# A change to a kernel

A Trainium2 kernel in Tile. Each change is traced through the code before it is run; then its result is given, and at the end why.

## The inputs

From the reference program:

~~~python
D_MODEL = 1024
BATCH = 1
SEQ = 2048
DEPTH = 1
CHUNK = 64
D_MIX = D_MODEL
HEAD_DIM = 64
SB_HEADS = D_MIX // 2 // HEAD_DIM
SB_WIDTH = SB_HEADS * HEAD_DIM
SC_GROUPS = D_MIX // 4 // HEAD_DIM
SC_WIDTH = SC_GROUPS * HEAD_DIM
SG_HEADS = D_MIX // 4 // HEAD_DIM
SG_WIDTH = SG_HEADS * HEAD_DIM
SB_BLOCK = 128
SC_KERNEL = 3
SG_CHUNK = 128
D_FF = 4 * D_MODEL
PROJ_WIDTH = 3 * SB_WIDTH + 3 * SC_WIDTH + 2 * SG_WIDTH
N_MOD = 6
EPS = 1e-6
kernel_name = "hybrid_sb_conv_gmlp_adaln_trunk"
_drawn_inputs = setup_inputs
def setup_inputs(seed: int = 0) -> dict:
    key = jax.random.key(seed)
    ks = jax.random.split(key, 16)
    f32 = jnp.float32
    L = DEPTH
    x = jax.random.normal(ks[0], (BATCH, SEQ, D_MODEL), f32)
    c = jax.random.normal(ks[1], (BATCH, D_MODEL), f32)
    ada_w = jax.random.normal(ks[2], (L, D_MODEL, N_MOD * D_MODEL), f32) * D_MODEL ** -0.5
    ada_b = jax.random.normal(ks[3], (L, N_MOD * D_MODEL), f32) * 0.02
    norm_mix_g = 1.0 + 0.02 * jax.random.normal(ks[4], (L, D_MODEL), f32)
    norm_mlp_g = 1.0 + 0.02 * jax.random.normal(ks[5], (L, D_MODEL), f32)
    w_in = jax.random.normal(ks[6], (L, D_MODEL, PROJ_WIDTH), f32) * D_MODEL ** -0.5
    conv_w = jax.random.normal(ks[7], (L, SC_KERNEL, SC_WIDTH), f32) * SC_KERNEL ** -0.5
    conv_b = jax.random.normal(ks[8], (L, SC_WIDTH), f32) * 0.02
    gmlp_norm_g = 1.0 + 0.02 * jax.random.normal(ks[9], (L, SG_WIDTH), f32)
    spatial_w = jax.random.normal(ks[10], (L, SG_HEADS, SG_CHUNK, SG_CHUNK), f32) * SG_CHUNK ** -0.5
    spatial_b = 1.0 + 0.1 * jax.random.normal(ks[11], (L, SG_HEADS, SG_CHUNK), f32)
    w_out = jax.random.normal(ks[12], (L, D_MIX, D_MODEL), f32) * D_MIX ** -0.5
    mlp_w1 = jax.random.normal(ks[13], (L, D_MODEL, D_FF), f32) * D_MODEL ** -0.5
    mlp_w2 = jax.random.normal(ks[14], (L, D_FF, D_MODEL), f32) * D_FF ** -0.5
    final_norm_g = 1.0 + 0.02 * jax.random.normal(ks[15], (D_MODEL,), f32)
    return {"x": x, "c": c, "ada_w": ada_w, "ada_b": ada_b,
            "norm_mix_g": norm_mix_g, "norm_mlp_g": norm_mlp_g, "w_in": w_in,
            "conv_w": conv_w, "conv_b": conv_b, "gmlp_norm_g": gmlp_norm_g,
            "spatial_w": spatial_w, "spatial_b": spatial_b, "w_out": w_out,
            "mlp_w1": mlp_w1, "mlp_w2": mlp_w2, "final_norm_g": final_norm_g}
def setup_inputs(seed=0):
    import zlib
    import numpy as np
    out = dict(_drawn_inputs(seed))
    spreads = {}
    factors = {'norm_mix_g': 3.079,
     'norm_mlp_g': 13.314,
     'conv_b': 38.488,
     'gmlp_norm_g': 60.015,
     'spatial_b': 10.259,
     'final_norm_g': 7.772}
    for name, (base, spread) in spreads.items():
        noise = np.random.default_rng([zlib.crc32(name.encode()), seed]).standard_normal(out[name].shape)
        drawn = base * np.exp(spread * noise) if base else spread * noise
        out[name] = __import__('jax').numpy.asarray(drawn.astype(out[name].dtype))
    for name, factor in factors.items():
        out[name] = (out[name] * factor).astype(out[name].dtype)
    return out
~~~

## The kernel

This version passes the check below. Parts that the changes do not touch are left out, as marked.

~~~python
from contextlib import ExitStack, nullcontext
import concourse.bass as bass
import concourse.tile as tile
from concourse import mybir
from concourse.bass import ds
from concourse.masks import make_identity
from concourse._compat import with_exitstack
F32 = mybir.dt.float32
F32R = mybir.dt.float32r
BF16 = mybir.dt.bfloat16
I32 = mybir.dt.int32
AF = mybir.ActivationFunctionType
ALU = mybir.AluOpType
AX = mybir.AxisListType
PSUM = bass.MemoryType.PSUM
DRAM = bass.MemoryType.DRAM
P = 128
D = 1024
S = 2048
KT = D // P
HALF = S // 2
G = 512
NG = HALF // G
UC = 256
H = 8
HD = 64
DFF = 4 * D
EPS = 1e-6
NEG = -1.0e38
STICK_GONE = 110.0
GELU_K = 1.5957691216057308
GELU_C = 0.044715
class Background:
    def __init__(self):
        self.queue, self.active, self.slow = [], [], []
    def tick(self):
        for lane in (self.active, self.slow[:1]):
            for gen in list(lane):
                if next(gen, self) is self:
                    (self.active if lane is self.active else self.slow).remove(gen)
        if self.queue:
            gen = self.queue.pop(0)
            if next(gen, self) is not self:
                self.active.append(gen)
    def now(self, gen):
        self.active.append(gen)
        return gen
    def finish(self, gen):
        for _ in gen:
            pass
        if gen in self.active:
            self.active.remove(gen)
    def drain(self):
        while self.queue or self.active:
            self.tick()
    def start(self, left):
        while len(self.queue) > left:
            gen = self.queue.pop(0)
            if next(gen, self) is not self:
                self.active.append(gen)
    def finish_all(self, gens):
        for gen in gens:
            if gen in self.queue:
                self.queue.remove(gen)
            self.finish(gen)
@with_exitstack
def trunk(ctx: ExitStack, tc: tile.TileContext, x, c, ada_w, ada_b, norm_mix_g, norm_mlp_g,
# ... lines 68 to 70 left out
    V, A, T, GP = nc.vector, nc.scalar, nc.tensor, nc.gpsimd
    load, store = nc.sync.dma_start, nc.gpsimd.dma_start
    x2 = x[0]
# ... lines 74 to 76 left out
    dram = ctx.enter_context(tc.tile_pool(name="dram", bufs=1, space=DRAM))
    const = ctx.enter_context(tc.tile_pool(name="const", bufs=1))
    hp = ctx.enter_context(tc.tile_pool(name="hp", bufs=1))
    wp = ctx.enter_context(tc.tile_pool(name="wp", bufs=2))
    lp = ctx.enter_context(tc.tile_pool(name="lp", bufs=6))
    ep = ctx.enter_context(tc.tile_pool(name="ep", bufs=5))
    sp = ctx.enter_context(tc.tile_pool(name="sp", bufs=4))
    pp = ctx.enter_context(tc.tile_pool(name="pp", bufs=4, space=PSUM))
    bg = Background()
    ident = const.tile([P, P], F32, name="ident")
    make_identity(nc, ident)
    cols = const.tile([P, 32], F32, name="cols")
    SH_M, SC_M, SH_F, SC_F = (cols[:, 8 * j:8 * j + 8] for j in range(4))
    def etile(name="e", dt=F32, shape=(P, G)):
        return ep.tile(list(shape), dt, name=name, tag="e")
    def landing(name="ld", shape=(P, 2 * G)):
        return lp.tile(list(shape), F32, name=name, tag="ld")
    def bank(name, n=G):
        return pp.tile([P, n], F32, name=name, tag="pp")
    def split(hi, lo, src, eng=None):
        if eng is A:
            A.copy(hi, src)
        else:
            V.tensor_copy(hi, src)
        V.tensor_tensor(lo, src, hi.bitcast(F32), ALU.subtract)
    class Unit:
        def __init__(self, pieces, n, gain=None):
            self.pieces, self.n, self.gain, self.raw, self.w = pieces, n, gain, None, None
        def fetch(self):
            if self.raw is None:
                self.raw = []
                for j in range(2):
                    raw = landing("raw")
                    for src, dst in self.pieces(j, raw):
                        load(out=dst, in_=src)
                    self.raw.append(raw)
        def ready(self):
            if self.w is None:
                self.fetch()
                w = wp.tile([P, 2, KT * UC], F32R, name="w", tag="w")
                for j in range(2):
                    sl = slice(j * KT * UC // 2, (j + 1) * KT * UC // 2)
                    if self.gain is not None:
                        V.tensor_tensor(self.raw[j], self.raw[j], self.gain, ALU.mult)
                    split(w[:, 0, sl], w[:, 1, sl], self.raw[j], A)
                self.w = w.rearrange("p s (k n) -> p s k n", n=self.n)
            return self.w
    def unit_cols(wd, *starts):
        width = UC // len(starts)
        def pieces(j, raw):
            r = raw.rearrange("p (k n) -> p k n", n=UC)
            for b, c0 in enumerate(starts):
                yield (wd[j * 512:(j + 1) * 512, c0:c0 + width].rearrange("(k p) n -> p k n", p=P),
                       r[:, :, b * width:(b + 1) * width])
        return Unit(pieces, UC)
    def unit_rows(wd, r0):
        def pieces(j, raw):
            yield wd[r0 + j * P:r0 + (j + 1) * P, :], raw
        return Unit(pieces, D)
    class Stream:
        def __init__(self, units):
            self.units, self.at = units, 0
        def done(self, unit):
            n = self.units.index(unit) + 2
            if n < len(self.units):
                self.units[n].ready()
        def last_group(self, unit):
            n = self.units.index(unit) + 2
            if n < len(self.units):
                self.units[n].fetch()
    PASSES = ((0, 0), (0, 1), (1, 0))
    def rstd_of(ss, n, scale):
        v = sp.tile([P, 4], F32, name="v", tag="v")[:, :n]
        r = sp.tile([P, 4], F32, name="r", tag="r")[:, :n]
        t = sp.tile([P, 4], F32, name="t", tag="t")[:, :n]
        V.tensor_scalar(v, ss, scale, EPS, ALU.mult, ALU.add)
        A.activation(r, v, AF.Ln)
        A.activation(r, r, AF.Exp, scale=-0.5)
        V.tensor_tensor(t, r, r, ALU.mult)
        V.tensor_tensor(t, t, v, ALU.mult)
        V.tensor_scalar(t, t, -0.5, 1.5, ALU.mult, ALU.add)
        V.tensor_tensor(r, r, t, ALU.mult)
        return r
    def sum_squares(dst, src):
        junk = sp.tile([P, D], BF16, name="junk", tag="junk", bufs=1)
        A.activation(junk[:, :src.shape[-1]], src, AF.Square, accum_out=dst)
    hT = [None] * NG
    def hT_slots(g):
        return [hp.tile([P, 2, G], F32R, name=f"h{g}_{k}", tag=f"h{g}_{k}") for k in range(KT)]
    def norm_T(src, g, sc, sh):
        xs = []
        ss = sp.tile([P, 4], F32, name="ss", tag="ss")
        for tb in range(4):
            t = landing("x")
            load(out=t, in_=src(tb))
            sum_squares(ss[:, tb:tb + 1], t)
            xs.append(t)
        r = rstd_of(ss, 4, 1.0 / D)
        for tb in range(4):
            V.tensor_scalar_mul(xs[tb], xs[tb], r[:, tb:tb + 1])
        yield
        slots = hT_slots(g)
        for k in range(KT):
            pt = bank("pt")
            for tb in range(4):
                T.transpose(pt[:, tb * P:(tb + 1) * P], xs[tb][:, k * P:(k + 1) * P], ident)
            f = etile("hf")
            A.activation(f, pt, AF.Identity, bias=sh[:, k:k + 1], scale=sc[:, k:k + 1])
            split(slots[k][:, 0], slots[k][:, 1], f, A)
            if k % 2:
                yield
        hT[g] = slots
    def cat_T(half, g):
        t0 = half * HALF + g * G
        slots = hT_slots(g)
        for k in range(0, KT, 2):
            t = landing("ct", (P, 2, G))
            if k < 4:
                load(out=t, in_=cat_a[half][k * P:(k + 2) * P, g * G:(g + 1) * G].rearrange(
                    "(k p) t -> p k t", p=P))
            else:
                for b in range(2):
                    load(out=t[:, b], in_=cat_b[k - 4 + b][half][:, g * G:(g + 1) * G])
            for b in range(2):
                split(slots[k + b][:, 0], slots[k + b][:, 1], t[:, b], A)
            yield
        hT[g] = slots
    def feat_major(ps, w, c0, hT):
        n = 0
        for k in range(KT):
            for a, b in PASSES:
                T.matmul(ps, lhsT=w[:, a, k, c0:c0 + P], rhs=hT[k][:, b], start=n == 0,
                         stop=n == 3 * KT - 1)
                n += 1
    def tok_major(ps, w, hT, tb):
        n = 0
        for k in range(KT):
            for a, b in PASSES:
                T.matmul(ps, lhsT=hT[k][:, a, tb * P:(tb + 1) * P], rhs=w[:, b, k, :],
                         start=n == 0, stop=n == 3 * KT - 1)
                n += 1
    def gelu(dst, ps, n):
        t = etile("gt")[:, :n]
        A.activation(t, ps, AF.Square, scale=GELU_C ** 0.5)
        V.scalar_tensor_tensor(t, t, 1.0, ps, ALU.add, ALU.mult)
        V.tensor_scalar_max(t, t, -25.0)
        A.activation(t, t, AF.Exp, scale=-GELU_K)
        A.activation(t, t, AF.Ln, bias=1.0)
        A.activation(t, t, AF.Exp, scale=-1.0)
        V.tensor_tensor(dst, t, ps, ALU.mult)
    qs = [dram.tile([H, 2, HD, HALF], F32, name=f"qs{hf}") for hf in range(2)]
    ks = [dram.tile([H, P, HALF], F32, name=f"ks{hf}") for hf in range(2)]
    vs = [dram.tile([H, HALF // P, P, P], F32, name=f"vs{hf}") for hf in range(2)]
    cs = [dram.tile([H, P, HALF // P], F32, name=f"cs{hf}") for hf in range(2)]
    cat_a = [dram.tile([H * HD, HALF], F32, name=f"cat_a{hf}") for hf in range(2)]
    cat_b = [[dram.tile([P, HALF], F32, name=f"cat_{k}_{hf}") for hf in range(2)] for k in range(4)]
    x1d = [dram.tile([G, D], F32, name=f"x1_{g}") for g in range(S // G)]
    with ExitStack() as ph:
        ac = ph.enter_context(tc.tile_pool(name="ac", bufs=1, reuse_waits="tile"))
        pl = ph.enter_context(tc.tile_pool(name="pl", bufs=1, reuse_waits="tile"))
        pz = ph.enter_context(tc.tile_pool(name="pz", bufs=2, space=PSUM, reuse_waits="tile"))
        pw = ph.enter_context(tc.tile_pool(name="pw", bufs=1, space=PSUM, reuse_waits="tile"))
        first = norm_T(lambda tb: x2[tb * P:(tb + 1) * P, :], 0, SC_M, SH_M)
        next(first)
        rows = etile("rows")[:, :P]
        V.memset(rows, 0.0)
        r0 = {}
        at = 0
        for nm, src in (("c", c[0].rearrange("(a n) -> a n", n=P)),
                        ("b", ada_b[0].rearrange("(a n) -> a n", n=P)),
                        ("gx", norm_mix_g[0].rearrange("(a n) -> a n", n=P)),
                        ("gl", norm_mlp_g[0].rearrange("(a n) -> a n", n=P)),
                        ("cw", conv_w[0].rearrange("t (a n) -> (t a) n", n=P)),
                        ("cb", conv_b[0].rearrange("(a n) -> a n", n=P))):
            n = src.shape[0]
            nc.scalar.dma_start(out=rows[at:at + n], in_=src)
            r0[nm] = at
            at += n
        par = const.tile([P, P], F32, name="par")
        pt = bank("ptr", P)
        T.transpose(pt, rows, ident)
        V.tensor_copy(par, pt)
        def pcol(nm, j, n=1):
            return par[:, r0[nm] + j:r0[nm] + j + n]
        cact = const.tile([P, KT], F32, name="cact")
        cden = const.tile([P, KT], F32, name="cden")
        A.activation(cden, pcol("c", 0, 8), AF.Exp, scale=-1.0)
        V.tensor_scalar_add(cden, cden, 1.0)
        V.reciprocal(cden, cden)
        V.tensor_tensor(cact, cden, pcol("c", 0, 8), ALU.mult)
        ones = const.tile([P, P], F32, name="ones")
        V.memset(ones, 1.0)
        def mod_sum(s, n0):
            for k in range(0, KT, 2):
                a = landing("aw", (P, 2, G))
                load(out=a, in_=ada_w[0, k * P:(k + 2) * P, n0:n0 + G].rearrange(
                    "(k p) n -> p k n", p=P))
                for b in range(2):
                    if k + b == 0:
                        V.tensor_scalar_mul(s, a[:, 0], cact[:, 0:1])
                    else:
                        V.scalar_tensor_tensor(s, a[:, b], cact[:, k + b:k + b + 1], s,
                                               ALU.mult, ALU.add)
                yield
        def mod_cols(dst, part, gain=None):
            for j in range(2):
                s = sp.tile([P, G], F32, name="msum", tag="msum", bufs=1)
                yield from mod_sum(s, part * D + j * G)
                ps = bank("pm", 4)
                for b in range(4):
                    T.matmul(ps[:, b:b + 1], lhsT=s[:, b * P:(b + 1) * P], rhs=ones[:, 0:1],
                             start=True, stop=True)
                o = dst[:, 4 * j:4 * j + 4]
                V.tensor_tensor(o, ps, pcol("b", part * 8 + 4 * j, 4), ALU.add)
                if gain:
                    V.scalar_tensor_tensor(o, o, 1.0, pcol(gain, 4 * j, 4), ALU.add, ALU.mult)
                yield
        def mod_rows(dst, part):
            load(out=dst, in_=ada_b[0:1, part * D:(part + 1) * D].partition_broadcast(P))
            for j in range(2):
                s = sp.tile([P, G], F32, name="msum", tag="msum", bufs=1)
                yield from mod_sum(s, part * D + j * G)
                ps = bank("pm")
                T.matmul(ps, lhsT=ones, rhs=s, start=True, stop=True)
                V.tensor_tensor(dst[:, j * G:(j + 1) * G], ps, dst[:, j * G:(j + 1) * G], ALU.add)
                yield
        identb = ac.tile([P, P], BF16, name="identb")
        mask = ac.tile([P, 256], BF16, name="mask")
        swT = ac.tile([P, 2, 4 * P], F32R, name="swT")
        sbias = ac.tile([P, 2, P], F32, name="sbias")
        gsg = ac.tile([P, UC], F32, name="gsg")
        def mixer_constants():
            V.tensor_copy(identb, ident)
            m32 = etile("m32")[:, :256]
            GP.memset(m32, 0.0)
            GP.affine_select(out=m32[:, P:], in_=m32[:, P:], pattern=[[-1, P]],
                             compare_op=ALU.is_gt, fill=NEG, base=0, channel_multiplier=1)
            GP.memset(m32[:, 0:P], NEG)
            V.tensor_copy(mask, m32)
            sw = etile("sw")
            swh = sw.rearrange("t (h s) -> t h s", h=4)
            load(out=swh, in_=spatial_w[0].rearrange("h t s -> t h s"))
            V.memset(swh[0:64, :, 64:P], 0.0)
            pt = bank("pts")
            for h in range(4):
                T.transpose(pt[:, h * P:(h + 1) * P], sw[:, h * P:(h + 1) * P], ident)
            split(swT[:, 0], swT[:, 1], pt, A)
            for h in range(4):
                o = (h % 2) * HD
                load(out=sbias[o:o + HD, h // 2, :],
                     in_=spatial_b[0, h:h + 1, :].partition_broadcast(HD))
            load(out=gsg, in_=gmlp_norm_g[0:1, :].partition_broadcast(P))
        gm_bc = ac.tile([P, D], F32, name="gm_bc")
        carry = ac.tile([P, 2, H, HALF // P], F32, name="carry")
        uhalo = [ac.tile([P, 2], F32, name=f"uhalo{p}") for p in range(2)]
        for t in uhalo:
            V.memset(t, 0.0)
        def weights(e, z, lo, init, save):
            A.activation(e, z, AF.Abs)
            A.activation(e, e, AF.Exp, scale=-1.0)
            A.activation(e, e, AF.Ln, bias=1.0)
            V.scalar_tensor_tensor(e, z, 0.0, e, ALU.max, ALU.add)
            for a, b in lo:
                r = e[:, a:b][:, ::-1]
                V.tensor_tensor_scan(r, r, r, init, ALU.add, ALU.bypass)
            V.tensor_copy(save, e.rearrange("p (b k) -> p b k", b=len(lo))[:, :, 0])
            V.tensor_tensor(e, z, e, ALU.subtract)
            A.activation(e, e, AF.Exp)
        def attention(half, pair, j, gl, qp, qq, kk, vv, a_sb):
            h = 2 * pair + j
            ib = 4 * gl + 2 * qp
            first = half == 0 and ib == 0
            z = pz.tile([P, G], F32, name="z", tag="z")
            last = None
            for b in range(2):
                o = (2 * qp + b) * P
                c0 = 256 * b if first and b == 0 else 256 * b + P
                zb = z[:, b * 256:(b + 1) * 256]
                with tc.issue_after(last.ins) if last is not None else nullcontext():
                    T.matmul(zb, lhsT=qq[:, 0, o:o + P], rhs=kk[:, o:o + 256], start=True, stop=False)
                    T.matmul(zb, lhsT=qq[:, 1, o:o + P], rhs=kk[:, o:o + 256], start=False, stop=False)
                    last = T.matmul(z[:, c0:(b + 1) * 256], lhsT=identb, rhs=mask[:, c0 - 256 * b:256],
                                    start=False, stop=True)
            e = etile()
            weights(e, z, ((0, 256), (256, G)), 0.0, carry[:, half, h, ib:ib + 2])
            yield
            yield
            wt = pw.tile([P, G], F32, name="wt", tag="wt")
            for m in range(4):
                T.transpose(wt[:, m * P:(m + 1) * P], e[:, m * P:(m + 1) * P], ident)
            wT = pl.tile([P, 2, G], F32R, name="wT", tag="wT")
            split(wT[:, 0], wT[:, 1], wt, A)
            yield
            av = pw.tile([P, 256], F32, name="av", tag="av")
# ... lines 371 to 380 left out
            lo = pl.tile([HD, 256], F32, name="avlo", tag="avlo")
# ... lines 382 to 385 left out
        class QK:
            def __init__(self, half, pair, vu):
                self.half, self.pair, self.vu, self.prev = half, pair, vu, [None, None]
            def __call__(self, gl, w):
# ... lines 390 to 395 left out
                for j in range(2):
                    own = slice(j * HD, (j + 1) * HD)
                    oth = slice(HD - j * HD, P - j * HD)
                    qq = pl.tile([P, 2, G], F32R, name="qq", tag="qq", bufs=3)
# ... lines 400 to 409 left out
                a_sb = pl.tile([P, G], F32, name="a_sb", tag="a_sb", bufs=2)
                tasks = []
                for j in range(2):
                    own = slice(j * HD, (j + 1) * HD)
                    oth = slice(HD - j * HD, P - j * HD)
                    kk = pl.tile([P, P + G], F32R, name="kk", tag="kk", bufs=3)
# ... lines 416 to 432 left out
        class VUnit:
            def __init__(self, half, hv, before):
                self.half, self.hv, self.before = half, hv, before
                self.blks, self.readers = {}, []
            def __call__(self, gl, w):
                half, hv = self.half, self.hv
                hs = slice(hv * 4, hv * 4 + 4)
                def tile_():
                    return pl.tile([P, 4, P], F32R, name="vt", tag="vt", bufs=9)
# ... lines 442 to 445 left out
                for tb in range(4):
                    if gl == 0 and tb == 3:
                        bg.finish_all(self.before.readers if self.before else ())
                    ps = bank("pv", UC)
                    tok_major(ps, w, hT[gl], tb)
                    vt = tile_()
                    pr = ps.rearrange("p (h d) -> p h d", h=4)
                    A.copy(vt[:, :, 0:HD], pr)
                    V.tensor_tensor(vt[:, :, HD:P], pr, vt[:, :, 0:HD].bitcast(F32), ALU.subtract)
                    store(out=vs[half][hs, 4 * gl + tb].rearrange("h p d -> p h d"),
                          in_=vt.bitcast(F32))
                    self.blks[4 * gl + tb] = vt
                    if tb % 2:
                        bg.tick()
        class Conv:
            def __init__(self, half):
                self.half, self.c, self.y = half, {}, {}
            def unit(self, *parts):
                def run(gl, w):
                    for n, (what, ct) in enumerate(parts):
                        ps = bank("pc")
                        feat_major(ps, w, n * P, hT[gl])
                        getattr(self, what)(ps, gl, ct)
                        bg.tick()
                return run
            def take_c(self, ps, gl, ct):
                t = pl.tile([P, G], F32, name="cch", tag="f", bufs=4)
                A.copy(t, ps)
                self.c[ct, gl] = t
            def take_h(self, ps, gl, ct):
                u = etile("u", F32, (P, G + 2))
                V.tensor_copy(u[:, 0:2], uhalo[ct])
                V.tensor_tensor(u[:, 2:], ps, self.c[ct, gl], ALU.mult)
                V.tensor_copy(uhalo[ct], u[:, G:G + 2])
                y = pl.tile([P, G], F32, name="y", tag="f", bufs=4)
                V.tensor_scalar(y, u[:, 2:], pcol("cw", 4 + ct), pcol("cb", ct), ALU.mult, ALU.add)
                V.scalar_tensor_tensor(y, u[:, 1:G + 1], pcol("cw", 2 + ct), y, ALU.mult, ALU.add)
                V.scalar_tensor_tensor(y, u[:, 0:G], pcol("cw", ct), y, ALU.mult, ALU.add)
                self.y[ct, gl] = y
            def take_b(self, ps, gl, ct):
                y = self.y[ct, gl]
                V.tensor_tensor(y, ps, y, ALU.mult)
                store(out=cat_b[ct][self.half][:, gl * G:(gl + 1) * G], in_=y)
        class Gate:
            def __init__(self, half):
                self.half, self.gu = half, {}
            def take_u(self, gl, w):
                for ct in range(2):
                    ps = bank("pu")
                    feat_major(ps, w, ct * P, hT[gl])
                    t = pl.tile([P, G], F32, name="gu", tag="f", bufs=4)
                    gelu(t, ps, G)
                    self.gu[ct, gl] = t
                    bg.tick()
            def take_v(self, gl, w):
                for tb in range(4):
                    ps = bank("pvs", UC)
                    tok_major(ps, w, hT[gl], tb)
                    vg = etile("vg")[:, :UC]
                    gelu(vg, ps, UC)
                    ss = sp.tile([P, 1], F32, name="ssv", tag="ssv")
                    sum_squares(ss, vg)
                    r = rstd_of(ss, 1, 1.0 / UC)
                    V.scalar_tensor_tensor(vg, vg, r[:, 0:1], gsg, ALU.mult, ALU.mult)
                    vn = pl.tile([P, 2, UC], F32R, name="vn", tag="vn", bufs=2)
                    split(vn[:, 0], vn[:, 1], vg)
                    bg.now(self.mix(gl, tb, vn))
                    if tb % 2:
                        bg.tick()
            def mix(self, gl, tb, vn):
                yield
                for pr in range(2):
                    pm = pz.tile([P, UC], F32, name="pmix", tag="z")
                    for n, (a, b) in enumerate(PASSES):
                        T.matmul(pm, lhsT=vn[:, a, pr * P:(pr + 1) * P],
                                 rhs=swT[:, b, pr * UC:(pr + 1) * UC], start=n == 0, stop=n == 2)
                    gt = self.gu[pr, gl][:, tb * P:(tb + 1) * P]
                    m = etile("mx")[:, :P]
                    for hh in range(2):
                        rr = slice(hh * HD, (hh + 1) * HD)
                        V.tensor_tensor(m[rr], pm[rr, hh * P:(hh + 1) * P], sbias[rr, pr, :], ALU.add)
                    V.tensor_tensor(gt, gt, m, ALU.mult)
                    if tb == 3:
                        store(out=cat_b[2 + pr][self.half][:, gl * G:(gl + 1) * G],
                              in_=self.gu[pr, gl])
        def all_gone(half):
            store(out=cs[half].rearrange("h p i -> p h i"), in_=carry[:, half])
            cm = sp.tile([P, 1], F32, name="cm", tag="cm")
            V.tensor_reduce(cm, carry[:, half, :, 2 - 2 * half:], AX.XY, ALU.min)
            pc = pp.tile([1, P], F32, name="pcm", tag="pp")
            T.transpose(pc, cm, ident)
            c1 = sp.tile([1, 1], F32, name="c1", tag="c1")
            V.tensor_reduce(c1, pc, AX.X, ALU.min)
            V.tensor_single_scalar(c1, c1, STICK_GONE, op=ALU.is_ge)
            ci = sp.tile([1, 1], I32, name="ci", tag="ci")
            V.tensor_copy(ci, c1)
            return ci
        def far_keys(half, ci):
            gone = nc.values_load(ci[0:1, 0:1], min_val=0, max_val=1)
            with tc.If(gone == 0):
                with tc.For_i(0, H, 1) as h:
                    ch = sp.tile([P, HALF // P], F32, name="ch", tag="ch", bufs=1)
                    load(out=ch, in_=cs[half][ds(h, 1)].rearrange("a p i -> p (a i)"))
                    for il in range(2 - 2 * half, HALF // P):
                        far_block(half, h, il, ch)
        def far_block(half, h, il, ch):
            qt = pl.tile([P, 2, P], F32R, name="gq", tag="qq", bufs=3)
# ... lines 553 to 556 left out
            av = pw.tile([P, P], F32, name="gav", tag="av")
# ... lines 558 to 564 left out
            for sn, (b0, n) in enumerate(spans):
# ... lines 566 to 572 left out
                z = pz.tile([P, G], F32, name="gz", tag="z")[:, :n * P]
# ... lines 574 to 577 left out
                wt = pw.tile([P, G], F32, name="gwt", tag="wt")
                for m in range(n):
                    T.transpose(wt[:, m * P:(m + 1) * P], e[:, m * P:(m + 1) * P], ident)
                wT = pl.tile([P, 2, G], F32R, name="wT", tag="wT")
# ... lines 582 to 591 left out
            lo = pl.tile([HD, 256], F32, name="avlo", tag="avlo")[:, :P]
# ... lines 593 to 595 left out
        QC, KC, VC, BC, CC, HC, UCOL, SV = 0, 512, 1024, 1536, 1792, 2048, 2304, 2560
        def phase1_blocks(half):
# ... lines 598 to 601 left out
            vu = [(unit_cols(w_in2, VC + n * UC), v[n]) for n in range(2)]
            return [
                [(unit_cols(w_in2, UCOL), gate.take_u), (unit_cols(w_in2, SV), gate.take_v)],
                [vu[0], qk[0]],
                [(unit_cols(w_in2, CC, HC), conv.unit(("take_c", 0), ("take_h", 0))), qk[1]],
                [vu[1], qk[2]],
                [(unit_cols(w_in2, BC, CC + P), conv.unit(("take_b", 0), ("take_c", 1))), qk[3]],
                [(unit_cols(w_in2, HC + P, BC + P), conv.unit(("take_h", 1), ("take_b", 1)))],
            ]
        def out_unit(half, n):
            cl = slice(n * UC, (n + 1) * UC)
            def run(gl, w):
                g = half * NG + gl
                for tb in range(4):
                    rows_ = slice(tb * P, (tb + 1) * P)
                    xr = etile("xr")[:, :UC]
                    load(out=xr, in_=x2[g * G + tb * P:g * G + (tb + 1) * P, cl])
                    ps = bank("po", UC)
                    tok_major(ps, w, hT[gl], tb)
                    t = etile("mo")[:, :UC]
                    V.tensor_tensor(t, ps, gm_bc[:, cl], ALU.mult)
                    V.tensor_tensor(t, t, xr, ALU.add)
                    store(out=x1d[g][rows_, cl], in_=t)
                    if tb % 2:
                        bg.tick()
            return run
        def out_blocks(half):
            us = [(unit_cols(w_out2, n * UC), out_unit(half, n)) for n in range(D // UC)]
            return [us[0:2], us[2:4]]
        blocks = [phase1_blocks(0), phase1_blocks(1), out_blocks(0), out_blocks(1)]
        mlp_units = [[(unit_cols(w1, u * UC), unit_rows(w2, u * UC)) for u in range(DFF // UC)]
                     for _ in range(2)]
        stream = Stream([u for seg in blocks for blk in seg for u, _ in blk]
                        + [u for half in mlp_units for pair in half for u in pair])
        def x_rows(half, gl):
            t0 = half * HALF + gl * G
            return lambda tb: x2[t0 + tb * P:t0 + (tb + 1) * P, :]
        def x1_rows(half, gl):
            return lambda tb: x1d[half * NG + gl][tb * P:(tb + 1) * P, :]
        def inputs(seg, gl):
            if seg < 2:
                return norm_T(x_rows(seg, gl), gl, SC_M, SH_M)
            if seg < 4:
                return cat_T(seg - 2, gl)
            return norm_T(x1_rows(0, gl), gl, SC_F, SH_F)
        spare = [hp.tile([P, 2, G], F32, name="aw0", tag=f"h1_{k}") for k in range(KT)]
        spare += [hp.tile([P, 2, G], F32, name="aw1", tag=f"h0_{k}") for k in range(4, KT)]
        late = wp.tile([P, 4, 2, G], F32, name="aw2", tag="w")
        spare += [late[:, k] for k in range(4)]
        for j in range(2):
            tiles = {}
            for k in range(0, KT, 2):
                for n, part in enumerate((1, 0)):
                    n0 = part * D + j * G
                    a = spare.pop(0)
                    load(out=a, in_=ada_w[0, k * P:(k + 2) * P, n0:n0 + G].rearrange(
                        "(k p) n -> p k n", p=P))
                    tiles[n * KT + k], tiles[n * KT + k + 1] = a[:, 0], a[:, 1]
            o = slice(4 * j, 4 * j + 4)
            total = etile("msum")
            ps = bank("pm", 4)
            prs = [pool.tile([P, 1], F32, name=f"psh{n}", tag=tag)
                   for n, (pool, tag) in enumerate(((pz, "z"), (pz, "z"), (pw, "wt"), (pw, "av")))]
            for k in range(KT):
                if k == 0:
                    V.tensor_scalar_mul(total, tiles[k], cact[:, 0:1])
                else:
                    V.scalar_tensor_tensor(total, tiles[k], cact[:, k:k + 1], total, ALU.mult, ALU.add)
                for b in range(4):
                    T.matmul(prs[b], lhsT=tiles[KT + k][:, b * P:(b + 1) * P], rhs=cact[:, k:k + 1],
                             start=k == 0, stop=k == KT - 1)
            for b in range(4):
                T.matmul(ps[:, b:b + 1], lhsT=total[:, b * P:(b + 1) * P], rhs=ones[:, 0:1],
                         start=True, stop=True)
            V.tensor_tensor(SC_M[:, o], ps, pcol("b", 8 + 4 * j, 4), ALU.add)
            V.scalar_tensor_tensor(SC_M[:, o], SC_M[:, o], 1.0, pcol("gx", 4 * j, 4), ALU.add, ALU.mult)
            for b in range(4):
                V.tensor_tensor(SH_M[:, 4 * j + b:4 * j + b + 1], prs[b], pcol("b", 4 * j + b), ALU.add)
            next(first)
            next(first)
            stream.units[j].ready()
        bg.finish(first)
        coming = bg.now(inputs(0, 1))
        mixer_constants()
        flags = {}
        for seg in range(4):
            for bn, blk in enumerate(blocks[seg]):
                last = bn == len(blocks[seg]) - 1
                for gl in range(NG):
                    if gl == 1 and coming is not None:
                        bg.finish(coming)
                        coming = None
                        if seg == 0:
                            bg.slow += [mod_rows(gm_bc, 2), mod_cols(SC_F, 4, "gl"), mod_cols(SH_F, 3)]
                    for unit, run in blk:
                        w = unit.ready()
                        if gl == NG - 1:
                            stream.last_group(unit)
                        run(gl, w)
                        if gl == NG - 1:
                            stream.done(unit)
                        if seg in (1, 2) and bn == 1 and gl == 0 and unit is blk[0][0]:
                            bg.drain()
                            far_keys(seg - 1, flags[seg - 1])
                    if seg in (1, 2) and bn == 0 and gl == 0:
                        flags[seg - 1] = all_gone(seg - 1)
                    if last:
                        if gl == 0:
                            nxt = bg.now(inputs(seg + 1, 0))
                        else:
                            bg.finish(nxt)
                            coming = bg.now(inputs(seg + 1, 1))
        while bg.slow:
            bg.tick()
    with ExitStack() as ph:
        ml = ph.enter_context(tc.tile_pool(name="ml", bufs=1, reuse_waits="tile"))
        py = ph.enter_context(tc.tile_pool(name="py", bufs=2, space=PSUM, reuse_waits="tile"))
        gf_bc = ml.tile([P, D], F32, name="gf_bc")
        fg_bc = ml.tile([P, D], F32, name="fg_bc")
        NU = DFF // UC
        load(out=fg_bc, in_=final_norm_g.rearrange("(a n) -> a n", a=1).partition_broadcast(P))
        for half in mlp_units:
            half[-1][1].gain = gf_bc
        bg.slow.append(mod_rows(gf_bc, 5))
        ys = {}
        def up(half, u, gl):
            wa = mlp_units[half][u][0].ready()
            if gl == NG - 1:
                stream.last_group(mlp_units[half][u][0])
            res = []
            for ft in range(2):
                ps = bank("pf")
                feat_major(ps, wa, ft * P, hT[gl])
                r = etile("r")
                A.activation(r, ps, AF.Relu)
                V.tensor_tensor(r, r, r, ALU.mult)
                a = ml.tile([P, 2, G], F32R, name="a", tag="a", bufs=6)
                split(a[:, 0], a[:, 1], r, A)
                res.append(a)
                bg.tick()
            if gl == NG - 1:
                stream.done(mlp_units[half][u][0])
            return res
        def down(half, u, gl, acts):
            wb = mlp_units[half][u][1].ready()
            if gl == NG - 1:
                stream.last_group(mlp_units[half][u][1])
            for tb in range(4):
                tg = 4 * gl + tb
                ps = py.tile([P, D], F32, name="pyt", tag="py")
# ... lines 752 to 760 left out
                if u == 0:
                    ys[tg] = ml.tile([P, D], F32, name=f"y{tg}")
# ... lines 763 to 773 left out
        def gate_and_add(half, gl, tb, y):
            xr = landing("xf")
            load(out=xr, in_=x1_rows(half, gl)(tb))
            yield
            V.tensor_tensor(y, y, gf_bc, ALU.mult)
            V.tensor_tensor(y, y, xr, ALU.add)
        def final(half, gl, tb, y, ps):
            ss = sp.tile([P, 2], F32, name="ssf", tag="ssf")
# ... lines 782 to 785 left out
            s1 = sp.tile([P, 1], F32, name="s1", tag="s1")
# ... lines 787 to 797 left out
        for half in range(2):
# ... lines 799 to 816 left out
_INS = ['x', 'c', 'ada_w', 'ada_b', 'norm_mix_g', 'norm_mlp_g', 'w_in', 'conv_w', 'conv_b',
        'gmlp_norm_g', 'spatial_w', 'spatial_b', 'w_out', 'mlp_w1', 'mlp_w2', 'final_norm_g']
_OUTS = [((1, 2048, 1024), 'float32')]
def kernel(**inputs):
# ... lines 821 to 827 left out
    for name in _INS:
        a = _np.ascontiguousarray(inputs[name])
        arrays[f"in_{name}_dram"] = a
        args.append(nc.dram_tensor(f"in_{name}_dram", a.shape, _mybir.dt.from_np(a.dtype),
                                   kind="ExternalInput").ap())
    for i, (shape, dtype) in enumerate(_OUTS):
        dt = _mybir.dt.from_np(_np.dtype(dtype))
        args.append(nc.dram_tensor(f"out_{i}_dram", shape, dt, kind="ExternalOutput").ap())
# ... lines 836 to 840 left out
~~~

## The check

Each version is built for the chip and then run in the instruction-level simulator with its race detector on. The run must end, and the outputs must be finite and agree with the reference within bounds. A version can fail by a data race, a semaphore race, a deadlock, NaN or inf, wrong values, a read of memory that it has not written, or a refusal by the build. The simulator fills memory that was never written with NaN and refuses most reads of bytes that still belong to an earlier tile. Tile gives a tile its slot at its first write; tiles of one tag take their slots in the order in which the code first writes them, while other ready work may be reordered; a deadlock over slots is found when the kernel is built. The race detector takes semaphore waits and drains, with what follows from them, as order. Queue order serves between TensorE's matmuls and transposes, except in the row-tile case below; on another engine it does not order a compute instruction's write after an earlier compute instruction's read, whatever the distance. It also counts as data races, when nothing orders them, two engines on one PSUM bank and 32-partition quadrant, reads included; two matmuls from different row tiles of one tiling mode into one bank and quadrant; and two Pool instructions in which different Q7 cores both read or both write the same 16 partitions, the cores being counted from each operand's start partition. A wait on an engine's compute instruction covers its earlier compute instructions. Most reads of SBUF or PSUM bytes last written under another tensor's name are refused, padding included.

## Change 1, to the kernel above

~~~diff
--- before.py
+++ after.py
@@ -163,7 +163,7 @@
     hT = [None] * NG
     def hT_slots(g):
         return [hp.tile([P, 2, G], F32R, name=f"h{g}_{k}", tag=f"h{g}_{k}") for k in range(KT)]
-    def norm_T(src, g, sc, sh):
+    def norm_T(src, g, sc, sh, early=0):
         xs = []
         ss = sp.tile([P, 4], F32, name="ss", tag="ss")
         for tb in range(4):
@@ -174,15 +174,19 @@
         r = rstd_of(ss, 4, 1.0 / D)
         for tb in range(4):
             V.tensor_scalar_mul(xs[tb], xs[tb], r[:, tb:tb + 1])
+        def turn(k):
+            pt = bank("pt")
+            for tb in range(4):
+                T.transpose(pt[:, tb * P:(tb + 1) * P], xs[tb][:, k * P:(k + 1) * P], ident)
+            return pt
+        turned = [turn(k) for k in range(early)]
         yield
         slots = hT_slots(g)
         for k in range(KT):
-            pt = bank("pt")
-            for tb in range(4):
-                T.transpose(pt[:, tb * P:(tb + 1) * P], xs[tb][:, k * P:(k + 1) * P], ident)
+            pt = turned[k] if k < early else turn(k)
             f = etile("hf")
             A.activation(f, pt, AF.Identity, bias=sh[:, k:k + 1], scale=sc[:, k:k + 1])
-            split(slots[k][:, 0], slots[k][:, 1], f, A)
+            split(slots[k][:, 0], slots[k][:, 1], f, V if early else A)
             if k % 2:
                 yield
         hT[g] = slots
@@ -236,7 +240,7 @@
         pl = ph.enter_context(tc.tile_pool(name="pl", bufs=1, reuse_waits="tile"))
         pz = ph.enter_context(tc.tile_pool(name="pz", bufs=2, space=PSUM, reuse_waits="tile"))
         pw = ph.enter_context(tc.tile_pool(name="pw", bufs=1, space=PSUM, reuse_waits="tile"))
-        first = norm_T(lambda tb: x2[tb * P:(tb + 1) * P, :], 0, SC_M, SH_M)
+        first = norm_T(lambda tb: x2[tb * P:(tb + 1) * P, :], 0, SC_M, SH_M, early=4)
         next(first)
         rows = etile("rows")[:, :P]
         V.memset(rows, 0.0)
@@ -658,25 +662,26 @@
                         "(k p) n -> p k n", p=P))
                     tiles[n * KT + k], tiles[n * KT + k + 1] = a[:, 0], a[:, 1]
             o = slice(4 * j, 4 * j + 4)
-            total = etile("msum")
-            ps = bank("pm", 4)
-            prs = [pool.tile([P, 1], F32, name=f"psh{n}", tag=tag)
-                   for n, (pool, tag) in enumerate(((pz, "z"), (pz, "z"), (pw, "wt"), (pw, "av")))]
-            for k in range(KT):
-                if k == 0:
-                    V.tensor_scalar_mul(total, tiles[k], cact[:, 0:1])
-                else:
-                    V.scalar_tensor_tensor(total, tiles[k], cact[:, k:k + 1], total, ALU.mult, ALU.add)
+            sums = []
+            for eng, ks in ((V, range(KT)), (GP, range(KT, KT + 4)), (V, range(KT + 4, 2 * KT))):
+                t = etile("msum")
+                for n, k in enumerate(ks):
+                    if n == 0:
+                        eng.tensor_scalar_mul(t, tiles[k], cact[:, k % KT:k % KT + 1])
+                    else:
+                        eng.scalar_tensor_tensor(t, tiles[k], cact[:, k % KT:k % KT + 1], t,
+                                                 ALU.mult, ALU.add)
+                sums.append(t)
+            ps = pz.tile([P, 4], F32, name="psc", tag="z")
+            pr = pz.tile([P, 4], F32, name="psh", tag="z")
+            for dst, parts in ((ps, sums[:1]), (pr, sums[1:])):
                 for b in range(4):
-                    T.matmul(prs[b], lhsT=tiles[KT + k][:, b * P:(b + 1) * P], rhs=cact[:, k:k + 1],
-                             start=k == 0, stop=k == KT - 1)
-            for b in range(4):
-                T.matmul(ps[:, b:b + 1], lhsT=total[:, b * P:(b + 1) * P], rhs=ones[:, 0:1],
-                         start=True, stop=True)
+                    for n, t in enumerate(parts):
+                        T.matmul(dst[:, b:b + 1], lhsT=t[:, b * P:(b + 1) * P], rhs=ones[:, 0:1],
+                                 start=n == 0, stop=n == len(parts) - 1)
             V.tensor_tensor(SC_M[:, o], ps, pcol("b", 8 + 4 * j, 4), ALU.add)
             V.scalar_tensor_tensor(SC_M[:, o], SC_M[:, o], 1.0, pcol("gx", 4 * j, 4), ALU.add, ALU.mult)
-            for b in range(4):
-                V.tensor_tensor(SH_M[:, 4 * j + b:4 * j + b + 1], prs[b], pcol("b", 4 * j + b), ALU.add)
+            V.tensor_tensor(SH_M[:, o], pr, pcol("b", 4 * j, 4), ALU.add)
             next(first)
             next(first)
             stream.units[j].ready()
~~~

### Trace

1. The diff, hunk by hunk.
- `norm_T` gains `early=0`. This is a signature only.
- The transposes move into `turn(k)`, which allocates `bank("pt")` (pool `pp`, tag `"pp"`, one 2 KiB bank of F32 `[P, 512]`). `turned = [turn(k) for k in range(early)]` runs before the first `yield`.
- Inside the k loop, `pt = turned[k] if k < early else turn(k)`, and the split runs on V when `early` is nonzero.
- The first group's call passes `early=4`.
- The modulation sums: three `etile("msum")` (tag `"e"`, 5 slots) filled by V, GP, V. The four `prs` banks and `bank("pm", 4)` become `ps` and `pr` from `pz`, tag `"z"` (2 slots). The loop variable is named `ks`. `SH_M[:, o]` is written by one V op.

2. PSUM budget. `pp` has 4 banks, `pz` has 2, and `pw` has 1 each for `wt` and `av`, which makes 8. The Trainium skill's PSUM page gives 8 banks per partition. The sum is unchanged by the diff, so there is no fifth `pp` slot and no room for one.

3. Is each new tile's content written before it is read? `turn(k)` reads `xs[tb]`, loaded into four of the six `lp` slots and scaled by `V.tensor_scalar_mul(xs[tb], xs[tb], r[:, tb:tb + 1])` ahead of `turned`. `ident` is built by `make_identity` earlier still. The contents are sound.

4. `pp` slots by hand, starting at `next(first)`.
- `turn(0)`: four transposes write `pt` into slot 0.
- `turn(1)`: slot 1. `turn(2)`: slot 2. `turn(3)`: slot 3.
- The generator yields. Nothing has read any of the four.
- The next `pp` allocation in code order is `pt = bank("ptr", P)`, first written by `T.transpose(pt, rows, ident)`. It is the fifth tile of the tag, so it needs slot 0, 1, 2 or 3 back.

Are there other `pp` tiles before it? In the printed lines none lies between `bg = Background()` and this point.

5. When does slot 0 come back? The release of `turned[0]` depends on all its accessors. Its only reader is `A.activation(f, pt, AF.Identity, bias=sh[:, k:k + 1], scale=sc[:, k:k + 1])`, k = 0, traced in the second `next(first)`, which stands after the j = 0 writes of `SC_M` and `SH_M`. It reads `SC_M[:, 0:1]` and `SH_M[:, 0:1]`. The same holds for k = 1, 2, 3 with columns 1, 2, 3.

6. What does `SC_M[:, 0:1]` need? `V.tensor_tensor(SC_M[:, o], ps, pcol("b", 8 + 4 * j, 4), ALU.add)` reads `par` through `pcol`. `par` has one writer: `V.tensor_copy(par, pt)`, with `pt` the `ptr` bank. The path through `cact` leads there too: `A.activation(cden, pcol("c", 0, 8), AF.Exp, scale=-1.0)`. `SH_M` reads `pcol("b", 4 * j, 4)`, again `par`.

The chain closes: the `ptr` transpose waits for a `pp` slot; every `pp` slot waits for an activation of k = 0..3; each activation waits for `SC_M` and `SH_M`; both wait for `par`; `par` waits for the `ptr` transpose.

7. Can reordering open the cycle? Ready work may move, but tiles of one tag are first written in the order the code writes them, so `ptr` cannot take a slot ahead of `turned[3]`. The four readers are not ready in any order, since their operands are true data dependences. Before the change the first `yield` came with no `pp` bank held, so `ptr` took slot 0 at once. With `early=3` one slot would have stayed free; with 4 none does. The cycle does not depend on timing.

8. The remaining places: the sums. `tiles[n * KT + k]` has n = 0 for part 1 (scale) and n = 1 for part 0 (shift). V's `range(8)` makes the scale sum. GP covers tiles 8..11 with `cact` columns 0..3, and V covers 12..15 with columns 4..7 by `k % KT`. First trip of GP: k = 8, `tensor_scalar_mul` with `cact[:, 0:1]`; last: k = 11, `cact[:, 3:4]`. The values agree with the old accumulation. GP's operands are all SBUF (`t`, `tiles`, `cact`), so the rule that GpSimd cannot touch PSUM is kept. GP reads and writes the same partitions with its own cores from start partition 0, and Tile supplies the waits.

9. The matmuls. For `pr`, each column b has start at n = 0 and stop at n = 1 before column b + 1 starts. The skill's PSUM page says a `first_mm` clears bits, not data, over the bank; column b is complete by then, so its sum survives. For `ps` there is one part with start and stop both true. Tag `"z"` holds two tiles for j = 0, and both are read by V before j = 1 reuses them. No fault here.

10. Tag `"e"`: `rows`, then three `msum` for j = 0, then `hf` tiles. `rows` is read only by the `ptr` transpose. Outside the cycle of step 6, five slots would turn over: each `msum` is released by its matmuls, and those need only `pz` banks, `ones` and SBUF.

11. The name `ks`. `for eng, ks in (...)` rebinds the name that held `ks = [dram.tile([H, P, HALF], F32, name=f"ks{hf}") for hf in range(2)]`, in the same function scope. After the loop it is `range(12, 16)`. Any later use as `ks[half]` would obtain an integer. The printed lines hold no later use; `QK.__call__` and `far_block` are partly left out, so this stays a hazard whose effect cannot be set down from the code shown.

12. The split on V: `V.tensor_copy(hi, src)` then `V.tensor_tensor(lo, src, hi.bitcast(F32), ALU.subtract)`, both in SBUF. This is the default path of `split`, already used for `vn`. It is legal.

13. Weighing. The certain fault on the printed lines is the `pp` slot cycle: four banks held by `turned` across the first `yield`, with `bank("ptr", P)` needed to compute the scale and shift that release them. It holds on every schedule and is a cycle the build can find. The rebinding of `ks` is second, as it rests on unprinted uses; it could stop the trace earlier with a Python error. The arithmetic, GP operands and PSUM flags raise nothing. The forecast is a deadlock over the `pp` slots.

Verdict before the run: it deadlocks (chance of passing: 2 in 100).

### Result

The version was refused by the build.

~~~text
ValueError: I-233: Engine Pool is invalid for TensorScalarPtr instruction. Must be DVE. A scalar_tensor_tensor runs only on the Vector engine (DVE), and the compiler refuses the program. Use nc.vector.scalar_tensor_tensor
  line 842, in kernel: trunk(tc, *args)
  line 672, in trunk: eng.scalar_tensor_tensor(t, tiles[k], cact[:, k % KT:k % KT + 1], t,
~~~

## Trying a fix

I-233 refuses the `eng.scalar_tensor_tensor` at line 672 on Engine Pool: it must be DVE. In the new triple `(GP, range(KT, KT + 4))`, k = 8 gives n = 0, a `tensor_scalar_mul`; k = 9 reaches the fused form. Step 8 checked memories, not the opcode. The repair forms product and sum separately on `GP`; scaling `tiles[k]` in place needs no tile, since nothing rereads it. The refusal comes before slots are placed, so the cycle of steps 4 to 6 still stands: the `ptr` bank moves to tag `"z"`, unused until `ps`. `ks` gets its own name, as left-out lines likely index it. In `pr`, `V` adding the halves first leaves one matmul per column.

~~~diff
--- before.py
+++ after.py
@@ -258,5 +258,5 @@
             at += n
         par = const.tile([P, P], F32, name="par")
-        pt = bank("ptr", P)
+        pt = pz.tile([P, P], F32, name="ptr", tag="z")
         T.transpose(pt, rows, ident)
         V.tensor_copy(par, pt)
@@ -664,16 +664,20 @@
             o = slice(4 * j, 4 * j + 4)
             sums = []
-            for eng, ks in ((V, range(KT)), (GP, range(KT, KT + 4)), (V, range(KT + 4, 2 * KT))):
+            for eng, span in ((V, range(KT)), (GP, range(KT, KT + 4)), (V, range(KT + 4, 2 * KT))):
                 t = etile("msum")
-                for n, k in enumerate(ks):
+                for n, k in enumerate(span):
                     if n == 0:
                         eng.tensor_scalar_mul(t, tiles[k], cact[:, k % KT:k % KT + 1])
+                    elif eng is GP:
+                        GP.tensor_scalar_mul(tiles[k], tiles[k], cact[:, k % KT:k % KT + 1])
+                        GP.tensor_tensor(t, t, tiles[k], ALU.add)
                     else:
-                        eng.scalar_tensor_tensor(t, tiles[k], cact[:, k % KT:k % KT + 1], t,
-                                                 ALU.mult, ALU.add)
+                        V.scalar_tensor_tensor(t, tiles[k], cact[:, k % KT:k % KT + 1], t,
+                                               ALU.mult, ALU.add)
                 sums.append(t)
+            V.tensor_tensor(sums[1], sums[1], sums[2], ALU.add)
             ps = pz.tile([P, 4], F32, name="psc", tag="z")
             pr = pz.tile([P, 4], F32, name="psh", tag="z")
-            for dst, parts in ((ps, sums[:1]), (pr, sums[1:])):
+            for dst, parts in ((ps, sums[:1]), (pr, sums[1:2])):
                 for b in range(4):
                     for n, t in enumerate(parts):
~~~

`GP` now issues only multiplies, of the form accepted at k = 8, and a plain add. Four `turned` banks fill `pp`, but `ptr` takes one of two `"z"` slots and frees it once `par` is copied; j = 0 then frees all four. Tag `"e"` turns over five slots, and the PSUM total stays at eight banks. The remaining risks are a rule on Pool's ops found later in the build and a slot order that left-out lines affect. Both look small. Chance of passing: 86 in 100.

The patched version passed the check.

The run confirms that Pool takes the separate multiply and add, and that this version builds and computes right values; it was not run on a chip. The patch cures the fault. It gives up summing the two shift halves in PSUM: `V` now waits for `GP` and adds them. The `"z"` bank, the new name for `ks` (a guess at left-out lines) and this add were not tested alone.

## Why change 1 failed

The rule that decides the case comes from the message: a `scalar_tensor_tensor` runs only on DVE. Before the change every printed one was issued on `V`, so the rule was kept without being stated. Operands that all lie in SBUF do not make an instruction legal on Pool.

On a chip. The build refuses this version, so no program exists and nothing reaches a chip.

The trace in hindsight. Step 8 went wrong: "GP's operands are all SBUF", so "the rule that GpSimd cannot touch PSUM is kept". It tested memory and did not ask whether Pool accepts the instruction. The printed code gave a hint, though not a proof: before the change no printed `scalar_tensor_tensor` runs on any engine but `V`, and `eng` first puts one on `GP`.

Step 5 places the activations of k = 1, 2, 3 with that of k = 0 in the second `next(first)`, but those of k = 2 and 3 are traced in the third; the chain is not changed by this. Step 13 repeats the error of step 8 where it says that the GP operands raise nothing, and its forecast of a deadlock was not the result. A slot cycle is found when Tile schedules, on leaving the context, whereas this illegal call raised during tracing and so came first.

The `pp` cycle of steps 4 to 7 follows from the code but was not run. The patched version does not have it, as the `ptr` transpose no longer waits for a `pp` slot. The effect of the `ks` rebinding in step 11 was not run either.

Step 9 takes the matmuls of `pr` in code order. Between two TensorE accesses to one bank of `pr` Tile keeps queue order, so that order was secured.

To carry over. When a change moves an instruction to another engine, check that the engine accepts the instruction as well as its operands; a `scalar_tensor_tensor` runs only on the Vector engine. A refused call during tracing comes before any slot deadlock that scheduling would find.
